# A change to a kernel

A Trainium2 kernel in raw Bass. Each change is traced through the code before it is run; then its result is given, and at the end why.

## The inputs

From the reference program:

~~~python
D_MODEL = 1024
BATCH = 1
SEQ = 1024
DEPTH = 1
D_MIX = D_MODEL
D_CONV = D_MIX // 2
CONV_GROUPS = 8
D_GLA = D_MIX - D_CONV
GLA_HEADS = 4
HEAD_V = D_GLA // GLA_HEADS
HEAD_K = HEAD_V // 2
D_GLA_K = GLA_HEADS * HEAD_K
GATE_RANK = 16
GATE_NORMALIZER = 16.0
CHUNK = 64
D_FF = 2816
CONV_WIDTH = 3
EPS = 1e-6
SPLIT_SIZES = (D_CONV, D_CONV, D_CONV,
               D_GLA_K, D_GLA_K, D_GLA, D_GLA,
               GATE_RANK, GATE_RANK)
D_IN = sum(SPLIT_SIZES)
N_MIXERS = 2
RMS_EPS = 1e-6
MLA_HEADS = 8
QK_NOPE_DIM = 128
QK_ROPE_DIM = 64
V_HEAD_DIM = 128
Q_LORA_RANK = 384
KV_LORA_RANK = 256
ROPE_THETA = 10000.0
Q_BLOCK = 128
MLA_WIDTH = MLA_HEADS * V_HEAD_DIM
MLA_QK_DIM = QK_NOPE_DIM + QK_ROPE_DIM
MLA_IN_WIDTH = Q_LORA_RANK + KV_LORA_RANK + QK_ROPE_DIM + MLA_WIDTH
HYENA_WIDTH = D_MODEL
HYENA_ORDER = 2
SHORT_CONV = 3
POS_EMB_DIM = 33
POS_BANDS = (POS_EMB_DIM - 1) // 2
FILTER_HIDDEN = 64
N_DIRS = 2
DECAY_TARGET = 1e-2
FAST_DECAY_PCT = 0.3
def setup_inputs(seed=0):
    out = dict(first_inputs(seed))
    for name, value in second_inputs(seed + 1).items():
        if name != "x":
            out[name + "_2"] = value
    return out
def setup_inputs(seed=0):
    import zlib
    import numpy as np
    out = dict(_drawn_inputs(seed))
    spreads = {}
    factors = {'gate_bias_fwd': 4.613,
     'gate_bias_bwd': 4.299,
     'l0_norm_2': 8.0,
     'l0_q_norm_2': 8.0,
     'l0_kv_norm_2': 8.0,
     'final_norm_2': 5.9}
    for name, (base, spread) in spreads.items():
        noise = np.random.default_rng([zlib.crc32(name.encode()), seed]).standard_normal(out[name].shape)
        drawn = base * np.exp(spread * noise) if base else spread * noise
        out[name] = jnp.asarray(drawn.astype(out[name].dtype))
    for name, factor in factors.items():
        out[name] = (out[name] * factor).astype(out[name].dtype)
    return out
~~~

## The kernel

This version passes the check below. Parts that the changes do not touch are left out, as marked.

~~~python
from contextlib import ExitStack
import concourse.bass as bass
from concourse import mybir
ACT = mybir.ActivationFunctionType
ALU = mybir.AluOpType
AX = mybir.AxisListType
F32 = mybir.dt.float32
F32R = mybir.dt.float32r
U8 = mybir.dt.uint8
P = 128
T = 1024
HT = 512
D = 1024
KT = D // P
# ... lines 15 to 20 left out
DMA = 16
EPS = 1e-6
MH = 8
ROPE = 64
QR, KVR = 384, 256
QT, KVT = QR // P, KVR // P
CT = QT + KVT
SOFT = (P + ROPE) ** -0.5
RING = 3
STG = 2
U_CONV = 13
U_OUT = 25
U_FF = 33
U_LOOP = U_FF + 4
U_L0 = 99
# ... lines 36 to 41 stand in the diff
C_BIAS = C_HN + 1
C_CA = C_BIAS + HEADS
C_CF = C_CA + 12
C_LOW = C_CF + 6 * FT
NC = C_LOW + 1
def block_kernel(nc, xT, w_units, cols, w_gate, cos_t, sin_t, ident_t, mask_t, outT):
    ctx = ExitStack()
    with ctx:
        def sem(name):
            return ctx.enter_context(nc.semaphore(name))
# ... lines 52 to 70 left out
        root = sb("root", [P, T])
        sq = sb("sq", [P, 2, T])
# ... lines 73 to 81 left out
        ch, gspill = over(("ch", [P, CT, T], F32R), ("gspill", [P, 3, T], F32))
# ... lines 83 to 103 left out
        kph, kpl, cost, sint, cl, cq, acc = over(
# ... lines 105 to 114 left out
        def slot(n):
            return psum[:, 2 * n:2 * n + 2, :].rearrange("p a b -> p (a b)")
# ... lines 117 to 126 left out
        w_high, w_split = sem("w_high"), sem("w_split")
# ... lines 128 to 131 left out
        h_hi, h_lo, sq_ready, sq_used = sem("h_hi"), sem("h_lo"), sem("sq_ready"), sem("sq_used")
        root_ready, rstd_ready, evac = sem("root_ready"), sem("rstd_ready"), sem("evac")
# ... lines 134 to 140 left out
        kout_ready = sem("kout_ready")
        kt_done, vt_done, kot_ready, vv_ready = sem("kt_done"), sem("vt_done"), sem("kot_ready"), sem("vv_ready")
        kv_done, state_step, sc_done, sc_masked = sem("kv_done"), sem("state_step"), sem("sc_done"), sem("sc_masked")
# ... lines 144 to 150 stand in the diff
        down_done, down_evac = sem("down_done"), sem("down_evac")
        rope_in, rope_part, kp_sum, kp_hi, kp_lo = sem("rope_in"), sem("rope_part"), sem("kp_sum"), sem("kp_hi"), sem("kp_lo")
        csq_ready, cacc_step, csum_done, c_root, c_rstd = sem("csq_ready"), sem("cacc_step"), sem("csum_done"), sem("c_root"), sem("c_rstd")
        c_norm, c_hi, c_lo = sem("c_norm"), sem("c_hi"), sem("c_lo")
        gate_silu, gate_out = sem("gate_silu"), [sem(f"gate_out{j}") for j in range(3)]
# ... lines 156 to 166 left out
        def wait(eng, s, v):
            if not isinstance(v, int) or v > 0:
                eng.wait_ge(s, v)
        PIECES = (
            ((1, 0, "N1", 6), (2, 0, "R1", 7), (2, 1, "V0", 7), (3, 0, "V1", 6), (3, 1, "K0", 7), (4, 0, "V2", 6),
             (4, 1, "K1", 7), (5, 0, "V3", 6), (5, 1, "N0", 7), (6, 0, "R0", 7)),
            ((1, 0, "N1", 6), (2, 0, "R1", 7), (3, 0, "K0", 6), (4, 0, "K1", 7), (5, 0, "N0", 6), (6, 0, "R0", 7)))
        AHEAD = ("K0", "K1", "N0", "R0")
        PAIR = len(PIECES[0]) + len(PIECES[1])
        def pieces(pair, par, step, place, last):
            base, found = pair * PAIR + (len(AHEAD) + len(PIECES[0]) * par), []
            for j, (at, where, kind, bk) in enumerate(PIECES[par]):
                if (at, where) == (step, place) and not (last and par and kind in AHEAD):
# ... lines 180 to 185 stand in the diff
        @block.sync
        def _(sync):
            def load(u, s, reuse):
                if reuse is not None:
                    sync.wait_ge(w_split, reuse)
# ... lines 191 to 196 left out
            before, main = (U_OUT + RING) // STG, (NU - STG) // STG
            with sync.Fori(0, before) as i:
# ... lines 199 to 227 left out
        def _(pool):
# ... lines 229 to 237 left out
            def split(u, s, slot_, loaded, used):
# ... lines 239 to 241 left out
                pool.tensor_tensor(wh[:, slot_], wstage[:, s], ones[:, :].unsqueeze(1).to_broadcast([P, 8, P]),
                                   ALU.mult).then_inc(w_high, 1)
                pool.wait_ge(w_high, u + 1)
                pool.tensor_tensor(wl[:, slot_], wstage[:, s], wh[:, slot_].bitcast(F32),
                                   ALU.subtract).then_inc(w_split, 1)
            def split_one(u):
                split(u, u % STG, u % RING, DMA * (u // STG + 1), u - RING + 1 if u >= RING else None)
            def split_six(i):
                for j in range(6):
                    split(i * 6 + j, j % STG, j % RING, i * (3 * DMA) + DMA * (j // STG + 1),
                          i * 6 + (j - RING + 1))
# ... lines 253 to 258 left out
            for h in range(1, HEADS):
# ... lines 260 to 263 left out
                pool.wait_ge(*((w_split, U_OUT + RING) if h == 1 else (ki_ready, h)))
# ... lines 265 to 270 left out
                pool.tensor_tensor(ko[:, :], kd[:, :], ko[:, :], ALU.mult).then_inc(kout_ready, 1)
                ki = (qk0, qk1)[h % 2][:, 1, :]
                pool.wait_ge(exp_k, h + 1)
                pool.tensor_tensor(ki, kd[:, :], ki, ALU.mult).then_inc(ki_ready, 1)
            for h in range(HEADS):
                pool.wait_ge(yb_hi, h + 1)
                pool.tensor_tensor(ybl[:, h, :], tys[h % 2][:, :], ybh[:, h, :].bitcast(F32),
# ... lines 278 to 284 stand in the diff
            pool.wait_ge(half_rstd, 5)
            for k in range(KT):
                pool.wait_ge(y_scaled, k + 1)
                pool.tensor_tensor(y3[:, k, 0:HT], y3[:, k, 0:HT], rstd[:, 0:HT], ALU.mult).then_inc(fin_half, 1)
        @block.tensor
        def _(pe):
            SPLIT = ((wh, 0), (wh, 1), (wl, 0))
            def products(out, wslot, b, x, xk, start, stop):
                for n, (w, part) in enumerate(SPLIT):
# ... lines 294 to 298 left out
            def unit(out, wslot, x):
                for k in range(KT):
                    mm = products(out, wslot, k, x, k, k == 0, k == KT - 1)
                mm.then_inc(unit_done, 1)
            def first_units(wslots, n):
                for k in range(KT):
                    pe.wait_ge(h_lo, n * KT + k + 1)
                    for j, wslot in enumerate(wslots):
# ... lines 307 to 314 stand in the diff
                    mm = pe.matmul(out[:, t], ones[:, :], x[:, t], start=start, stop=stop)
                return mm
            def sum_half(half, n):
                pe.matmul(bank(n), ones[:, :], root[:, half * HT:half * HT + HT], start=True,
# ... lines 319 to 328 stand in the diff
                            pe.wait_ge(evac, 1)
# ... lines 330 to 336 stand in the diff
            for g in range(HEADS):
                pe.wait_ge(evac, 11 + g)
                for half in range(2):
# ... lines 340 to 342 left out
            with pe.Fori(0, 4) as j:
                for r in range(3):
                    pe.wait_ge(w_split, j * 3 + (U_CONV + r + 1))
                    pe.wait_ge(evac, j * 3 + (15 + r))
                    unit(slot((17 + r) % 3), (U_CONV + r) % RING, H)
            def gla_turn(h):
# ... lines 349 to 351 left out
                else:
                    pe.wait_ge(evac, 29)
# ... lines 354 to 395 left out
            def gla_norm(h):
                pe.wait_ge(osq_ready, h + 1)
                sums(slot(0), sq[:, 0, :]).then_inc(osum_done, 1)
            Y = [((yah, yal), k) for k in range(4)] + [((ybh, ybl), k) for k in range(4)]
            def out_unit(m, ks=range(KT)):
                pe.wait_ge(w_split, m + (U_OUT + 1))
                pe.wait_ge(evac, m + 27)
# ... lines 403 to 434 left out
            pe.wait_ge(w_split, U_FF)
            pe.wait_ge(evac, 27 + KT - 1)
            for half in range(2):
                t = slice(half * HT, half * HT + HT)
                for k, (x, xk) in enumerate(Y):
# ... lines 440 to 442 left out
                    for n, (w, part) in enumerate(SPLIT):
                        mm = pe.matmul(bank(4 + half), w[:, (U_FF - 1) % RING, k, :], x[part][:, xk, t],
                                       start=k == 0 and n == 0, stop=k == KT - 1 and n == 2)
# ... lines 446 to 460 stand in the diff
                for m in range(KT):
                    if not isinstance(groups, int) or groups or m >= 2:
                        pe.wait_ge(down_evac, groups * KT + (m - 1))
                    for kk in range(2):
                        mm = products(slot(2 + m % 2), (wslot + kk) % RING, m, (ah, al), 2 * buf + kk,
# ... lines 466 to 470 left out
            def ff_group(i, d, first):
                base = i * 12 + (U_LOOP + 6 * d)
                for j in range(4):
                    pe.wait_ge(w_split, base + (j + 1))
                    pe.wait_ge(up_evac, j + 1 if first and j < 2 else i * 8 + (4 * (1 + d) + j - 1))
# ... lines 476 to 482 left out
            pe.wait_ge(w_split, U_L0)
            pe.wait_ge(a_lo, 22)
            for half in range(2):
                t = slice(half * HT, half * HT + HT)
                for m in range(KT):
# ... lines 488 to 493 left out
                    for kk in range(2):
                        for n, (w, part) in enumerate(SPLIT):
                            mm = pe.matmul(bank(4 + m % 4), w[:, (U_LOOP + 60 + kk) % RING, m, :],
# ... lines 497 to 499 left out
                        mm.then_inc(down_done, 1)
                    else:
# ... lines 502 to 532 stand in the diff
                t = slice(half * HT, half * HT + HT)
                for n, k in enumerate(tiles):
                    for m, (w, x) in enumerate(((wh, ch), (wh, cl), (wl, ch))):
                        mm = pe.matmul(out, w[:, wslot, b0 + n, :], x[:, k, t], start=n == 0 and m == 0,
                                       stop=n == len(tiles) - 1 and m == 2)
                return mm
            def piece(number, kind, bk, out_before, pair, par):
                ahead = kind in AHEAD
# ... lines 541 to 547 stand in the diff
                    mm = project(bank(bk), u % RING, 2 * QT, (QT, QT + 1), half)
                elif kind[0] == "N":
                    mm = project(bank(bk), u % RING, 0, range(QT), half)
                elif kind[0] == "R":
                    mm = project(bank(bk), u % RING, QT, range(QT), half)
                else:
                    for n in range(2):
                        tok = slice((2 * half + n) * P, (2 * half + n + 1) * P)
                        for k in range(KVT):
                            for m, (x, w) in enumerate(((ch, wh), (cl, wh), (ch, wl))):
                                mm = pe.matmul(bank(bk)[:, 2 * P * n:2 * P * n + 2 * P], x[:, QT + k, tok],
                                               w[:, u % RING, 2 * k:2 * k + 2, :],
                                               start=k == 0 and m == 0, stop=k == KVT - 1 and m == 2)
                mm.then_inc(piece_done, 1)
# ... lines 562 to 593 left out
            def head_pair(pair, first, last):
                for par in range(2):
                    for n in range(8):
                        scores(pair, par, n)
                        before = (pair, 0) if par else (pair - 1, 1)
                        for todo_piece in pieces(pair, par, n, 0, last):
                            piece(*todo_piece, pair, par)
                        if n == 2 and not (first and par == 0):
# ... lines 602 to 605 left out
                            turn(pair, par, n - 2)
                        elif not (first and par == 0):
                            turn(*before, n + 6)
# ... lines 609 to 615 stand in the diff
            head_pair(3, False, True)
            def last_products(m, k, halves=(0, 1)):
                for n in range(3):
                    w, part = SPLIT[n]
                    for half in halves:
                        t = slice(half * HT, half * HT + HT)
                        mm = pe.matmul(slot(m % 3)[:, t], w[:, (U_LAST + m) % RING, k, :], head_parts(k)[part][:, t],
                                       start=k == 0 and n == 0, stop=k == KT - 1 and n == 2)
                return mm
            def first_heads(m, ks):
                pe.wait_ge(w_split, U_LAST + m + 1)
# ... lines 627 to 645 left out
            for m in range(2, KT - 1):
                pe.wait_ge(w_split, U_LAST + m + 1)
                if m >= 3:
                    pe.wait_ge(evac, 51 + m - 2)
# ... lines 650 to 652 left out
            pe.wait_ge(w_split, NU)
            pe.wait_ge(evac, 51 + KT - 3)
# ... lines 655 to 664 left out
        def _(act):
            act.dma_start(col[:, :], cols).then_inc(col_in, DMA)
            for k in range(KT):
                act.dma_start(xin[:, k, :], xT[k]).then_inc(x_in[k], DMA)
            act.dma_start(wg[:, :, :], w_gate).then_inc(const_in, DMA)
            act.dma_start(idn[:, :], ident_t).then_inc(const_in, DMA)
# ... lines 671 to 679 stand in the diff
                act.wait_ge(half_sum, count)
                take_root(root[:, half * HT:half * HT + HT], bank(n), D, None, half_root)
            act.wait_ge(col_in, DMA)
# ... lines 683 to 689 stand in the diff
                for j in range(3):
                    act.wait_ge(evac, i * 3 + (j + 2))
                    if j == 2:
# ... lines 693 to 695 left out
            with act.Fori(0, 4) as i:
                spills(i)
            act.wait_ge(rstd_ready, 1)
            for g in range(HEADS):
                z = sq[:, g % 2, :]
                act.wait_ge(evac, 14 + g)
                if g:
                    act.wait_ge(la_ready, g)
                act.activation(root[:, :], z, ACT.Abs).then_inc(gate_fn, 1)
                act.wait_ge(gate_fn, 3 * g + 1)
                act.activation(root[:, :], root[:, :], ACT.Exp, scale=-1.0).then_inc(gate_fn, 1)
                act.wait_ge(gate_fn, 3 * g + 2)
                act.activation(root[:, :], root[:, :], ACT.Ln, bias=1.0).then_inc(gate_fn, 1)
# ... lines 709 to 731 left out
            def decay_k(h):
                act.wait_ge(*((sc_done, 2 * (h - 1)) if h >= 2 else (unit_done, U_OUT)))
                act.activation((qk0, qk1)[h % 2][:, 1, :], cum[:, h, :], ACT.Exp, scale=-1 / 16).then_inc(exp_k, 1)
            def decay_q(h):
                act.wait_ge(*((o_done, h - 1) if h >= 2 else (unit_done, U_OUT)))
# ... lines 737 to 754 left out
            for h in range(HEADS):
# ... lines 756 to 762 left out
                act.activation(sq[:, 0, :], slot(0), ACT.Square).then_inc(osq_ready, 1)
# ... lines 764 to 773 left out
            def out_tile(m, b):
                act.wait_ge(unit_done, m + (U_OUT + 1))
# ... lines 776 to 778 left out
                act.activation(sq[:, b % 2, :], slot((b + 1) % 3), ACT.Square).then_inc(evac, 1)
# ... lines 780 to 782 left out
            for half in range(2):
                t = slice(half * HT, half * HT + HT)
                act.wait_ge(*((unit_done, U_FF) if half else (half_done, 1)))
# ... lines 786 to 788 left out
                act.activation(sq[:, 1, t], bank(4 + half), ACT.Square).then_inc(evac if half else half_tile, 1)
                half_roots(half, 6 + half, half + 1)
            def residual(n, gain, source, dest):
                for k in range(KT):
                    act.wait_ge(res_ready, (n - 1) * KT + k + 1)
                    act.dma_start(dest[k], yo[:, k, :]).then_inc(res_out, DMA)
# ... lines 795 to 801 stand in the diff
                act.wait_ge(tap_sum, p * 6 + 3)
                act.activation(cc[:, 0, :], cc[:, 0, :], ACT.Silu).then_inc(act_silu, 1)
                act.wait_ge(a_mul, p + 1)
# ... lines 805 to 807 left out
            def ff_group(i, d, first):
                for j in range(2):
                    if not first:
# ... lines 811 to 814 left out
            with act.Fori(1, 5) as i:
# ... lines 816 to 820 left out
            for half in range(2):
                t = slice(half * HT, half * HT + HT)
                for m in range(KT):
# ... lines 824 to 829 left out
                    act.activation(sq[:, m % 2, t], yo[:, m, t], ACT.Square).then_inc(fsq_ready, 1)
# ... lines 831 to 835 left out
            act.activation(kph[:, :], root[:, :], ACT.Copy).then_inc(kp_hi, 1)
            for n in range(CT):
                act.wait_ge(evac, 39 + n)
                if n >= 2:
                    act.wait_ge(cacc_step, n - 1)
                act.activation(sq[:, n % 2, :], cq[:, n, :], ACT.Square).then_inc(csq_ready, 1)
            def gate_tile(m, r):
                act.wait_ge(evac, m + 44)
                act.activation(gspill[:, r, :], gspill[:, r, :], ACT.Silu).then_inc(gate_silu, 1)
                act.wait_ge(gate_silu, m + 1)
# ... lines 846 to 855 stand in the diff
                        act.wait_ge(res_out, 2 * KT * DMA)
# ... lines 857 to 864 stand in the diff
                    act.wait_ge(qp_sum, pair * 4 + (2 * par + g + (3 if kind in AHEAD else 1)))
                    act.activation(qhi[:, :], rope[:, 0, :], ACT.Copy).then_inc(qp_hi, 1)
                    return
                act.wait_ge(piece_done, number + 1)
                half = int(kind[1])
                if kind[0] == "K":
                    out = knh[:, 1 - par, half * HT:half * HT + HT]
                elif kind[0] == "N":
                    out = qnh[:, half, :]
                else:
                    out = vh[:, 2 * half:2 * half + 2, :].rearrange("p a b -> p (a b)")
                act.activation(out, bank(bk), ACT.Copy).then_inc(piece_hi, 1)
# ... lines 877 to 896 left out
            def load_head(k):
# ... lines 898 to 902 left out
                act.dma_start(sq[:, k % 2, :], heads[k]).then_inc(o_in[k % 2], DMA)
            def head_high(k):
                act.wait_ge(o_in[k % 2], DMA * (k // 2 + 1))
                act.activation(head_parts(k)[0], sq[:, k % 2, :], ACT.Copy).then_inc(oh_ready, 1)
# ... lines 907 to 910 left out
            def head_pair(pair, first, last):
                for par in range(2):
                    before = (pair, 0) if par else (pair - 1, 1)
                    for n in range(8):
# ... lines 915 to 940 left out
                        if last and par and n >= 3:
                            if n == 3:
                                act.wait_ge(piece_done, 4 * PAIR)
                            if n >= 4:
# ... lines 945 to 951 stand in the diff
            head_pair(3, False, True)
            normalise(3, 1, 7)
# ... lines 954 to 959 left out
            for g in range(2):
                t = slice(g * HT, g * HT + HT)
                act.wait_ge(og_ready, 2 * MH - 1 + g)
                act.activation(head_parts(7)[0][:, t], root[:, t], ACT.Copy).then_inc(oh_ready, 1)
# ... lines 964 to 966 left out
            for m in range(KT - 1):
                act.wait_ge(evac, 52 + m)
                if m >= 2:
                    act.wait_ge(facc_step, m - 1)
                act.activation(sq[:, m % 2, :], y3[:, m, :], ACT.Square).then_inc(fsq_ready, 1)
                act.activation(y3[:, m, :], y3[:, m, :], ACT.Copy,
                               scale=col[:, C_FIN + m:C_FIN + m + 1]).then_inc(y_scaled, 1)
            for half in range(2):
                t = slice(half * HT, half * HT + HT)
                act.wait_ge(evac, 51 + KT + half)
                act.wait_ge(facc_step, KT - 2)
                act.activation(sq[:, (KT - 1) % 2, t], y3[:, KT - 1, t], ACT.Square).then_inc(fsq_ready, 1)
# ... lines 979 to 986 left out
        def _(dve):
            f32 = lambda ap: ap.bitcast(F32)
            def inverse(n):
                dve.wait_ge(root_ready, n)
                dve.reciprocal(rstd[:, :], root[:, :]).then_inc(rstd_ready, 1)
                dve.wait_ge(rstd_ready, n)
            def half_inverse(half, count):
                dve.wait_ge(half_root, count)
                t = slice(half * HT, half * HT + HT)
                dve.reciprocal(rstd[:, t], root[:, t]).then_inc(half_rstd, 1)
            def low_of(src, gain, n, k):
                dve.wait_ge(h_hi, n * KT + k + 1)
                dve.scalar_tensor_tensor(hl[:, k, :], src, col[:, gain + k:gain + k + 1], f32(hh[:, k, :]),
                                         ALU.mult, ALU.subtract).then_inc(h_lo, 1)
            def scaled(out, src, signal):
# ... lines 1002 to 1007 stand in the diff
                                rstd[:, 0:2 * P].rearrange("p (a b) -> p a b", a=2)).then_inc(mask_set, 1)
            dve.wait_ge(mask_set, 4)
            inverse(1)
            dve.wait_ge(unit_done, 1)
            scaled(lr[:, :], slot(0)[0:32, :], evac)
            dve.memset(prod[:, 0:1], 0.0)
            dve.memset(prod[:, T + 1:T + 2], 0.0).then_inc(pad_set, 1)
            def spills(i):
                for j in range(3):
                    dve.wait_ge(unit_done, i * 3 + (j + 2))
                    if not isinstance(i, int):
                        dve.wait_ge(spilled[j], i * DMA)
                    scaled(spill[:, j, :], slot((1 + j) % 3), evac)
# ... lines 1021 to 1024 left out
            for g in range(HEADS):
                z = sq[:, g % 2, :]
                dve.wait_ge(gate_done, g + 1)
                dve.tensor_scalar(z, slot((13 + g) % 3), col[:, C_BIAS + g:C_BIAS + g + 1], None,
                                  ALU.add).then_inc(evac, 1)
                dve.wait_ge(gate_fn, 3 * g + 3)
                dve.scalar_tensor_tensor(z, z, 0.0, root[:, :], ALU.min, ALU.subtract).then_inc(la_ready, 1)
                dve.wait_ge(la_ready, g + 1)
                dve.tensor_tensor_scan(cum[0:CH, g, :], m01[0:CH, :], z[0:CH, :], 0.0, ALU.mult,
                                       ALU.add).then_inc(cum_ready, 1)
                dve.tensor_tensor_scan(cum[CH:P, g, ::-1], m01[CH:P, ::-1], z[CH:P, ::-1], 0.0, ALU.mult,
                                       ALU.add).then_inc(cum_ready, 1)
            dve.wait_ge(pad_set, 1)
            with dve.Fori(0, 4) as j:
# ... lines 1039 to 1043 left out
                dve.wait_ge(evac, j * 3 + 19)
                dve.tensor_tensor(prod[:, 1:T + 1], prod[:, 1:T + 1], gc[:, :], ALU.mult).then_inc(prod_ready, 1)
                dve.wait_ge(prod_ready, j + 1)
                dve.wait_ge(conv_mid, j + 1)
                dve.scalar_tensor_tensor(conv[:, :], prod[:, 0:T], tap(0), conv[:, :], ALU.mult,
                                         ALU.add).then_inc(conv_sum, 1)
                dve.wait_ge(conv_sum, j * 3 + 1)
                dve.scalar_tensor_tensor(conv[:, :], prod[:, 2:T + 2], tap(2), conv[:, :], ALU.mult,
                                         ALU.add).then_inc(conv_sum, 1)
                dve.wait_ge(unit_done, j * 3 + (U_CONV + 3))
                scaled(gb[:, :], slot(1), evac)
                dve.wait_ge(evac, j * 3 + 20)
                dve.wait_ge(conv_sum, j * 3 + 2)
                dve.tensor_tensor(conv[:, :], conv[:, :], gb[:, :], ALU.mult).then_inc(conv_sum, 1)
# ... lines 1058 to 1061 left out
            dve.wait_ge(unit_done, U_OUT)
# ... lines 1063 to 1067 left out
            def queries(h):
# ... lines 1069 to 1071 left out
                dve.scalar_tensor_tensor(qi, qd[:, :], CH ** -0.5, qi, ALU.mult, ALU.mult).then_inc(qi_ready, 1)
            def first_keys():
# ... lines 1074 to 1081 left out
                dve.tensor_tensor(ko[:, :], kd[:, :], ko[:, :], ALU.mult).then_inc(kout_ready, 1)
                dve.wait_ge(exp_k, 1)
                dve.tensor_tensor(qk0[:, 1, :], kd[:, :], qk0[:, 1, :], ALU.mult).then_inc(ki_ready, 1)
            def masked(h, s):
# ... lines 1086 to 1092 left out
                dve.tensor_tensor(sc[:, s * HT:(s + 1) * HT], scf[:, :], scb[:, :], ALU.add).then_inc(sc_ready, 1)
            def states(h):
# ... lines 1095 to 1098 left out
                for n in range(NCH - 1):
                    for way, rows, c, to in ((0, slice(0, CH), n, n + 1),
# ... lines 1101 to 1103 left out
                        dve.scalar_tensor_tensor(spv[rows, to, :], spv[rows, c, :],
                                                 dec[rows, h % 2, c:c + 1], chunk_kv(c)[rows, :], ALU.mult,
                                                 ALU.add).then_inc(state_step, 1)
            def head_norm(h):
                out = tys[h % 2][:, :]
                dve.wait_ge(oroot, h + 1)
                dve.reciprocal(root[:, :], root[:, :]).then_inc(o_norm, 1)
                dve.wait_ge(o_norm, 3 * h + 1)
                dve.tensor_tensor(out, out, root[:, :], ALU.mult).then_inc(o_norm, 1)
                dve.wait_ge(o_norm, 3 * h + 2)
                dve.wait_ge(g_in, DMA * (h + 1))
                dve.scalar_tensor_tensor(out, out, col[:, C_HN:C_HN + 1], sgo[:, :], ALU.mult,
                                         ALU.mult).then_inc(o_norm, 1)
# ... lines 1117 to 1128 left out
            def add_squares(out, src, m, signal, count):
                if m == 0:
                    dve.tensor_copy(out, src).then_inc(signal, 1)
                else:
                    dve.wait_ge(signal, count)
                    dve.tensor_tensor(out, out, src, ALU.add).then_inc(signal, 1)
            for m in range(KT - 1):
                dve.wait_ge(evac, 30 + m)
                add_squares(root[:, :], sq[:, m % 2, :], m, acc_step, m)
            dve.wait_ge(acc_step, KT - 1)
            for half in range(2):
                t = slice(half * HT, half * HT + HT)
                dve.wait_ge(*((evac, 37) if half else (half_tile, 1)))
                dve.tensor_tensor(root[:, t], root[:, t], sq[:, 1, t], ALU.add).then_inc(acc_step, 1)
                half_inverse(half, 1 + half)
            def residual(n, post, gain):
                for k in range(KT + 1):
                    if k < KT:
                        c = (n - 1) * KT + k
                        dve.scalar_tensor_tensor(yo[:, k, :], yo[:, k, :], col[:, post + k:post + k + 1],
                                                 rstd[:, :], ALU.mult, ALU.mult).then_inc(res_scaled, 1)
                        dve.wait_ge(res_scaled, c + 1)
                        dve.wait_ge(xr_in[k % 2], DMA * (4 * (n - 1) + k // 2 + 1))
                        dve.tensor_tensor(yo[:, k, :], yo[:, k, :], xr[:, k % 2, :],
                                          ALU.add).then_inc(res_ready, 1)
# ... lines 1154 to 1164 left out
            def ff_pair(p, b, base, between, first=0):
                tap = lambda s, n: col[:, bass.ds(p * 6 + (C_CF + 3 * s + n), 1)]
                for s in range(2):
# ... lines 1168 to 1170 left out
                    dve.tensor_scalar(cc[:, s, :], uu[:, s, 1:T + 1], tap(s, 1), None, ALU.mult).then_inc(tap_sum, 1)
                    if s:
                        between(0)
                    for n in (0, 2):
                        dve.wait_ge(tap_sum, p * 6 + (3 * s + n // 2 + 1))
                        dve.scalar_tensor_tensor(cc[:, s, :], uu[:, s, n:n + T], tap(s, n), cc[:, s, :], ALU.mult,
                                                 ALU.add).then_inc(tap_sum, 1)
# ... lines 1178 to 1180 left out
                dve.tensor_tensor(cc[:, 1, :], cc[:, 1, :], cc[:, 0, :], ALU.mult).then_inc(a_mul, 1)
# ... lines 1182 to 1187 left out
            def down(base, groups, m):
# ... lines 1189 to 1192 left out
                dve.tensor_tensor(yo[:, m, :], yo[:, m, :], slot(2 + m % 2), ALU.add).then_inc(down_evac, 1)
# ... lines 1194 to 1203 left out
            def last_squares(c):
# ... lines 1205 to 1207 left out
                if m:
                    dve.wait_ge(acc_step, KT + 1 + c)
                    dve.tensor_tensor(root[:, t], root[:, t], sq[:, m % 2, t], ALU.add).then_inc(acc_step, 1)
                else:
                    dve.tensor_copy(root[:, t], sq[:, 0, t]).then_inc(acc_step, 1)
            for c in range(2 * KT):
# ... lines 1214 to 1217 left out
                else:
                    dve.wait_ge(unit_done, U_L0)
                dve.tensor_tensor(yo[:, m, t], yo[:, m, t], bank(4 + m % 4), ALU.add).then_inc(down_evac, 1)
# ... lines 1221 to 1229 left out
            def rotate(src, cosv, sinv, out, tmp, parts, count, signal, mid):
                dve.tensor_tensor(out, src, cosv, ALU.mult).then_inc(mid, 1)
                dve.tensor_tensor(tmp[0:64, :], src[64:P, :], sinv[64:P, :], ALU.mult)
                dve.tensor_tensor(tmp[64:P, :], src[0:64, :], sinv[0:64, :], ALU.mult).then_inc(parts, 1)
                dve.wait_ge(parts, count)
                dve.tensor_tensor(out, out, tmp, ALU.add).then_inc(signal, 1)
            dve.wait_ge(rope_in, 2 * DMA)
            dve.wait_ge(unit_done, U_L0 + 1)
            scaled(acc[:, :], slot(0), evac)
            dve.wait_ge(evac, 38)
            rotate(acc[:, :], cost[:, :], sint[:, :], root[:, :], sq[:, 0, :], rope_part, 1, kp_sum, qp_part)
            dve.wait_ge(kp_hi, 1)
            dve.tensor_tensor(kpl[:, :], root[:, :], f32(kph[:, :]), ALU.subtract).then_inc(kp_lo, 1)
# ... lines 1243 to 1274 stand in the diff
                dve.tensor_tensor(dst, src, f32(high_), ALU.subtract).then_inc(signal, 1)
            def piece(number, kind, bk, out_before, pair, par):
                half = int(kind[1])
                if kind[0] == "R":
                    t = slice(half * HT, half * HT + HT)
                    c = pair * 4 + (2 * par + half + (3 if kind in AHEAD else 1))
                    dve.wait_ge(piece_done, number + 1)
                    rotate(bank(bk), cost[:, t], sint[:, t], rope[:, 0, :], rope[:, 1, :], piece_out, number + 1,
                           qp_sum, qp_part)
                    dve.wait_ge(qp_hi, c)
                    dve.wait_ge(qp_sum, c)
                    dve.scalar_tensor_tensor(qps[:, half, :], f32(qhi[:, :]), col[:, C_LOW:C_LOW + 1],
                                             rope[:, 0, :], ALU.mult, ALU.add).then_inc(qp_lo, 1)
                    return
                if kind[0] == "K":
                    part = slice(half * HT, half * HT + HT)
                    out, high = knl[:, 1 - par, part], knh[:, 1 - par, part]
                elif kind[0] == "N":
                    out, high = qnl[:, half, :], qnh[:, half, :]
                else:
                    out, high = (x[:, 2 * half:2 * half + 2, :].rearrange("p a b -> p (a b)") for x in (vl, vh))
                low(out, bank(bk), high, plain(number, pair, par, kind), piece_hi, piece_out)
# ... lines 1297 to 1302 left out
            def maxima(pair, par, n):
# ... lines 1304 to 1307 left out
                dve.tensor_scalar(stat[:, n % 4, 1:2], stat[:, n % 4, 0:1], -SOFT, None,
                                  ALU.mult).then_inc(s_bias, 1)
            def inverse_sum(pair, par, n):
                c = pair * 16 + (8 * par + n)
                dve.wait_ge(s_exp, c + 1)
                dve.reciprocal(stat[:, n % 4, 3:4], stat[:, n % 4, 2:3]).then_inc(s_inv, 1)
# ... lines 1314 to 1317 left out
            def gated(pair, par, g):
# ... lines 1319 to 1322 left out
                dve.tensor_tensor(root[:, t], bank(6), rstd[:, t], ALU.mult).then_inc(og_ready, 1)
            def head_pair(pair, first, last):
                for par in range(2):
                    before = (pair, 0) if par else (pair - 1, 1)
                    for n in range(8):
                        maxima(pair, par, n)
                        for todo_piece in pieces(pair, par, n, 0, last):
                            piece(*todo_piece, pair, par)
                        if n == 2 and not (first and par == 0):
# ... lines 1332 to 1336 left out
                        elif not (first and par == 0):
                            turned(*before, n + 6)
                        for todo_piece in pieces(pair, par, n, 1, last):
                            piece(*todo_piece, pair, par)
                        inverse_sum(pair, par, n)
                        if last and par and n >= 3:
                            head_low(n - 3)
# ... lines 1344 to 1350 stand in the diff
            head_pair(3, False, True)
            turned(3, 1, 6)
            head_low(5)
            turned(3, 1, 7)
            head_low(6)
            for g in range(2):
# ... lines 1357 to 1359 left out
                low(head_parts(7)[1][:, t], root[:, t], head_parts(7)[0][:, t], MH + g, oh_ready, ol_ready)
            for m in range(KT - 1):
                dve.wait_ge(unit_done, U_LAST + m + 1)
                dve.wait_ge(res_in[m], DMA)
                dve.tensor_tensor(y3[:, m, :], slot(m % 3), res[:, m, :], ALU.add).then_inc(evac, 1)
# ... lines 1365 to 1367 left out
            for half in range(2):
                t = slice(half * HT, half * HT + HT)
                dve.wait_ge(half_done, half + 2)
                dve.tensor_tensor(y3[:, KT - 1, t], slot((KT - 1) % 3)[:, t], res[:, KT - 1, t],
                                  ALU.add).then_inc(evac, 1)
                dve.wait_ge(fsq_ready, 3 * KT + half)
                dve.wait_ge(facc_step, KT - 1)
                dve.tensor_tensor(root[:, t], root[:, t], sq[:, (KT - 1) % 2, t], ALU.add).then_inc(facc_step, 1)
                half_inverse(half, 5 + half)
            dve.wait_ge(half_rstd, 6)
            for k in range(KT):
                dve.wait_ge(y_scaled, k + 1 if k < KT - 1 else KT + 1)
                dve.tensor_tensor(y3[:, k, HT:T], y3[:, k, HT:T], rstd[:, HT:T], ALU.mult).then_inc(fin_ready, 1)
# ... lines 1381 to 1442 left out
def _tables(np):
    inv = (1.0 / (np.float32(10000.0) ** (np.arange(0, ROPE, 2, dtype=np.float32) / np.float32(ROPE)))).astype(np.float32)
# ... lines 1445 to 1473 left out
~~~

## The check

Each version is built for the chip and then run in the instruction-level simulator with its race detector on. The run must end, and the outputs must be finite and agree with the reference within bounds. A version can fail by a data race, a semaphore race, a deadlock, NaN or inf, wrong values, a read of memory that it has not written, or a refusal by the build. The simulator fills memory that was never written with NaN and refuses most reads of bytes that still belong to an earlier tile.

## Change 1, to the kernel above

~~~diff
--- before.py
+++ after.py
@@ -36,6 +36,7 @@
 U_ATT = 113
 U_LAST = 125
 NU = 133
+L0_SLOTS = (0, 1, 2, 3, 0, 1, 2, 3, 0, 1, 2, 0, 1, 2)
 C_PRE, C_POST, C_FPRE, C_FPOST, C_L0, C_FIN = (KT * n for n in range(6))
 C_CN = 6 * KT
 C_HN = C_CN + CT
@@ -144,7 +145,7 @@
         sc_ready, o_done, osq_ready, osum_done = sem("sc_ready"), sem("o_done"), sem("osq_ready"), sem("osum_done")
         oroot, o_norm, yb_hi, yb_lo = sem("oroot"), sem("o_norm"), sem("yb_hi"), sem("yb_lo")
         acc_step, half_sum, half_root, half_rstd = sem("acc_step"), sem("half_sum"), sem("half_root"), sem("half_rstd")
-        half_tile = sem("half_tile")
+        half_tile, norm_sum = sem("half_tile"), sem("norm_sum")
         xr_in, res_scaled, res_ready, res_out = [sem("xr_in0"), sem("xr_in1")], sem("res_scaled"), sem("res_ready"), sem("res_out")
         yo_zero, up_evac, tap_sum = sem("yo_zero"), sem("up_evac"), sem("tap_sum")
         act_silu, a_mul, a_hi, a_lo = sem("act_silu"), sem("a_mul"), sem("a_hi"), sem("a_lo")
@@ -180,6 +181,8 @@
                     before = max((k + 1 for k in range(j) if PIECES[par][k][3] == bk), default=bk - 7)
                     found.append((base + j, kind, bk, base + before))
             return found
+        def first_banks(number):
+            return 6 + number % 2, number - 1
         def out_of_6(pair, par, step):
             last = max(j for j, p in enumerate(PIECES[par]) if p[0] <= step and p[3] == 6)
             return pair * PAIR + (len(AHEAD) + len(PIECES[0]) * par) + last + 1
@@ -278,7 +281,18 @@
                                    ALU.subtract).then_inc(yb_lo, 1)
             for u in range(U_OUT + RING, (U_OUT // 6 + 1) * 6):
                 split_one(u)
-            with pool.Fori(U_OUT // 6 + 1, NU // 6) as i:
+            def add_tiles(n):
+                for k in range(1, KT):
+                    pool.wait_ge(sq_ready, n * KT + k + 1)
+                    pool.tensor_tensor(root[:, :], root[:, :], sq[:, k % 2, :], ALU.add).then_inc(sq_used, 1)
+                    pool.wait_ge(sq_used, n * (KT - 1) + k)
+            for u in range((U_OUT // 6 + 1) * 6, U_FF + RING):
+                split_one(u)
+            add_tiles(1)
+            with pool.Fori((U_FF + RING) // 6, (U_L0 + RING) // 6) as i:
+                split_six(i)
+            add_tiles(2)
+            with pool.Fori((U_L0 + RING) // 6, NU // 6) as i:
                 split_six(i)
             for u in range(NU // 6 * 6, NU):
                 split_one(u)
@@ -307,8 +321,8 @@
                         mm = products(slot(j), wslot, k, (hh, hl), k, k == 0, k == KT - 1)
                         if k == KT - 1:
                             mm.then_inc(unit_done, 1)
-                    pe.wait_ge(sq_ready, n * KT + k + 1)
-                    sums(slot(3), sq[:, k % 2, :], k == 0, k == KT - 1).then_inc(sq_used, 1)
+                pe.wait_ge(sq_used, (n + 1) * (KT - 1))
+                sums(slot(3), root[:, :]).then_inc(norm_sum, 1)
             def sums(out, x, start=True, stop=True):
                 for half in range(2):
                     t = slice(half * HT, half * HT + HT)
@@ -319,10 +333,10 @@
                           stop=True).then_inc(half_sum, 1)
             H = (hh, hl)
             pe.wait_ge(ones_set, 1)
-            pe.wait_ge(w_split, 1)
-            first_units((0,), 0)
-            def spilled_units(i):
-                for j in range(3):
+            pe.wait_ge(w_split, 2)
+            first_units((0, 1), 0)
+            def spilled_units(i, first=0):
+                for j in range(first, 3):
                     pe.wait_ge(w_split, i * 3 + (j + 2))
                     if isinstance(i, int):
                         if j == 2:
@@ -330,7 +344,7 @@
                     else:
                         pe.wait_ge(evac, i * 3 + (j - 1))
                     unit(slot((1 + j) % 3), (1 + j) % 3, H)
-            spilled_units(0)
+            spilled_units(0, 1)
             with pe.Fori(1, 4) as i:
                 spilled_units(i)
             pe.wait_ge(const_in, 3 * DMA)
@@ -446,15 +460,13 @@
                 mm.then_inc(unit_done if half else half_done, 1)
             pe.wait_ge(acc_step, KT + 1)
             sum_half(1, 7)
-            pe.wait_ge(w_split, U_FF + 2)
+            pe.wait_ge(w_split, U_FF + 3)
             pe.wait_ge(evac, 37)
             pe.wait_ge(half_root, 2)
-            first_units((U_FF % RING, (U_FF + 1) % RING), 1)
-            for j in range(2, 4):
-                pe.wait_ge(w_split, U_FF + j + 1)
-                if j == 3:
-                    pe.wait_ge(root_ready, 2)
-                unit(slot(j), (U_FF + j) % RING, H)
+            first_units([(U_FF + j) % RING for j in range(3)], 1)
+            pe.wait_ge(w_split, U_FF + 4)
+            pe.wait_ge(root_ready, 2)
+            unit(slot(3), (U_FF + 3) % RING, H)
             def down(base, buf, groups, wslot=(U_LOOP + 4) % RING):
                 pe.wait_ge(w_split, base + 2)
                 pe.wait_ge(a_lo, groups * 2 + 2)
@@ -502,31 +514,25 @@
                         mm.then_inc(unit_done, 2)
             pe.wait_ge(acc_step, 3 * KT + 1)
             sum_half(1, 1)
-            pe.wait_ge(w_split, U_L0 + 2)
+            pe.wait_ge(w_split, U_L0 + 3)
             pe.wait_ge(up_evac, 44)
             pe.wait_ge(half_root, 4)
-            first_units((0, 1), 2)
-            for j in range(2, 6):
+            first_units((0, 1, 2), 2)
+            for j in range(3, len(L0_SLOTS)):
                 pe.wait_ge(w_split, U_L0 + j + 1)
-                if j >= 3:
-                    pe.wait_ge(evac, 37 + j - 2)
-                unit(slot(j % 3), j % RING, H)
-            def gate_unit(m, r):
-                pe.wait_ge(w_split, m + (U_L0 + 7))
-                pe.wait_ge(evac, m + 41)
-                unit(slot(r), r, H)
-            pe.wait_ge(root_ready, 3)
-            for m in range(2):
-                gate_unit(m, m)
-            for n in range(2):
-                pe.wait_ge(cacc_step, (QT, CT)[n])
-                if n:
-                    pe.wait_ge(c_root, 1)
-                sums(slot(3), acc[:, :]).then_inc(csum_done, 1)
-            with pe.Fori(0, 2) as i:
-                for r in range(3):
-                    gate_unit(i * 3 + (2 + r), (2 + r) % 3)
-            pe.wait_ge(evac, 51)
+                if j == 3:
+                    pe.wait_ge(root_ready, 3)
+                else:
+                    pe.wait_ge(evac, 38 + max(n for n in range(j) if L0_SLOTS[n] == L0_SLOTS[j]))
+                unit(slot(L0_SLOTS[j]), j % RING, H)
+                if j in (8, 9):
+                    if j == 8:
+                        pe.wait_ge(evac, 45)
+                    else:
+                        pe.wait_ge(c_root, 1)
+                    pe.wait_ge(cacc_step, (QT, CT)[j - 8])
+                    sums(slot(3), (acc, root)[j - 8][:, :]).then_inc(csum_done, 1)
+            pe.wait_ge(c_root, 2)
             pe.wait_ge(c_lo, CT)
             pe.wait_ge(kp_lo, 1)
             def project(out, wslot, b0, tiles, half):
@@ -541,7 +547,7 @@
                 u = U_ATT + (1 if kind[0] == "V" else (2, 3)[par] if ahead else 2 * par)
                 pe.wait_ge(w_split, pair * 3 + (u + 1))
                 wait(pe, piece_out, out_before)
-                if bk == 6:
+                if bk == 6 and not (isinstance(pair, int) and pair < 0):
                     wait(pe, og_ready, pair * 4 + (2 * par - (1 if kind == "N1" else 0)))
                 half = int(kind[1])
                 if kind[0] == "K":
@@ -609,7 +615,8 @@
                         for todo_piece in pieces(pair, par, n, 1, last):
                             piece(*todo_piece, pair, par)
             for number, kind in enumerate(AHEAD):
-                piece(number, kind, 7, number, -1, 1)
+                piece(number, kind, *first_banks(number), -1, 1)
+            pe.wait_ge(evac, 51)
             head_pair(0, True, False)
             with pe.Fori(1, 3) as pair:
                 head_pair(pair, False, False)
@@ -671,9 +678,9 @@
             act.dma_start(rstd[:, 0:2 * P], mask_t).then_inc(const_in, DMA)
             def high_and_square(src, gain, n, k):
                 act.activation(hh[:, k, :], src, ACT.Copy, scale=col[:, gain + k:gain + k + 1]).then_inc(h_hi, 1)
-                if n * KT + k >= 2:
-                    act.wait_ge(sq_used, n * KT + k - 1)
-                act.activation(sq[:, k % 2, :], src, ACT.Square).then_inc(sq_ready, 1)
+                if k >= 3:
+                    act.wait_ge(sq_used, n * (KT - 1) + k - 2)
+                act.activation(sq[:, k % 2, :] if k else root[:, :], src, ACT.Square).then_inc(sq_ready, 1)
             def take_root(out, src, count, done, signal):
                 act.activation(out, src, ACT.Sqrt, bias=epsc[:, :], scale=1.0 / count).then_inc(signal, 1)
             def half_roots(half, n, count):
@@ -683,7 +690,7 @@
             for k in range(KT):
                 act.wait_ge(x_in[k], DMA)
                 high_and_square(xin[:, k, :], C_PRE, 0, k)
-            act.wait_ge(sq_used, KT)
+            act.wait_ge(norm_sum, 1)
             act.wait_ge(ones_set, 1)
             take_root(root[:, :], slot(3), D, None, root_ready)
             def spills(i):
@@ -795,7 +802,7 @@
                     if k + 2 < KT:
                         act.dma_start(xr[:, k % 2, :], source[k + 2]).then_inc(xr_in[k % 2], DMA)
                     high_and_square(yo[:, k, :], gain, n, k)
-                act.wait_ge(sq_used, (n + 1) * KT)
+                act.wait_ge(norm_sum, n + 1)
                 take_root(root[:, :], slot(3), D, None, root_ready)
             residual(1, C_FPRE, xT, resid1)
             def ff_pair(p, b):
@@ -846,10 +853,7 @@
                 act.dma_start(gates[m], gspill[:, r, :]).then_inc(gate_out[r], DMA)
             for n in range(2):
                 act.wait_ge(csum_done, n + 1)
-                act.wait_ge(kp_lo, 1)
-                if n:
-                    act.wait_ge(c_norm, QT)
-                take_root(root[:, :], slot(3), (QR, KVR)[n], None, c_root)
+                take_root((acc, root)[n][:, :], slot(3), (QR, KVR)[n], None, c_root)
                 for k in (range(QT), range(QT, CT))[n]:
                     act.wait_ge(c_norm, k + 1)
                     if k == 0:
@@ -857,8 +861,6 @@
                     act.activation(ch[:, k, :], cq[:, k, :], ACT.Copy).then_inc(c_hi, 1)
             for m in range(KT):
                 gate_tile(m, m % 3)
-            for j, s in enumerate(gate_out):
-                act.wait_ge(s, (3, 3, 2)[j] * DMA)
             def piece(number, kind, bk, out_before, pair, par):
                 if kind[0] == "R":
                     g = int(kind[1])
@@ -945,7 +947,10 @@
                                 load_head(n - 2)
                             head_high(n - 3)
             for number, kind in enumerate(AHEAD):
-                piece(number, kind, 7, number, -1, 1)
+                if kind == "N0":
+                    for j, gate_stored in enumerate(gate_out):
+                        act.wait_ge(gate_stored, (3, 3, 2)[j] * DMA)
+                piece(number, kind, *first_banks(number), -1, 1)
             head_pair(0, True, False)
             with act.Fori(1, 3) as pair:
                 head_pair(pair, False, False)
@@ -1002,6 +1007,10 @@
                 dve.tensor_tensor(out, src, rstd[0:out.shape[0], :], ALU.mult).then_inc(signal, 1)
             for k in range(KT):
                 low_of(xin[:, k, :], C_PRE, 0, k)
+                if k:
+                    dve.wait_ge(sq_ready, k + 1)
+                    dve.tensor_tensor(root[:, :], root[:, :], sq[:, k % 2, :], ALU.add).then_inc(sq_used, 1)
+                    dve.wait_ge(sq_used, k)
             dve.wait_ge(const_in, 3 * DMA)
             for n in range(4):
                 dve.tensor_copy(mask[:, :, n * P:(n + 1) * P],
@@ -1243,32 +1252,35 @@
             dve.wait_ge(kp_lo, 1)
             for n in range(CT):
                 dve.wait_ge(unit_done, U_L0 + n + 2)
-                scaled(cq[:, n, :], slot((1 + n) % 3), evac)
+                scaled(cq[:, n, :], slot(L0_SLOTS[1 + n]), evac)
                 dve.wait_ge(csq_ready, n + 1)
+                total = (acc if n < QT else root)[:, :]
                 if n in (0, QT):
-                    if n:
-                        dve.wait_ge(csum_done, 1)
-                    dve.tensor_copy(acc[:, :], sq[:, n % 2, :]).then_inc(cacc_step, 1)
+                    dve.tensor_copy(total, sq[:, n % 2, :]).then_inc(cacc_step, 1)
                 else:
                     dve.wait_ge(cacc_step, n)
-                    dve.tensor_tensor(acc[:, :], acc[:, :], sq[:, n % 2, :], ALU.add).then_inc(cacc_step, 1)
+                    dve.tensor_tensor(total, total, sq[:, n % 2, :], ALU.add).then_inc(cacc_step, 1)
             def gate_tile(m):
                 dve.wait_ge(unit_done, U_L0 + 7 + m)
                 if m >= 3:
                     dve.wait_ge(gate_out[m % 3], DMA * (m // 3))
-                scaled(gspill[:, m % 3, :], slot(m % 3), evac)
+                scaled(gspill[:, m % 3, :], slot(L0_SLOTS[6 + m]), evac)
             dve.wait_ge(res_out, 2 * KT * DMA)
+            gate_tile(0)
+            gate_tile(1)
             for n in range(2):
-                gate_tile(n)
                 dve.wait_ge(c_root, n + 1)
-                dve.reciprocal(root[:, :], root[:, :]).then_inc(c_rstd, 1)
+                inv = (acc, root)[n][:, :]
+                dve.reciprocal(inv, inv).then_inc(c_rstd, 1)
                 dve.wait_ge(c_rstd, n + 1)
                 for k in (range(QT), range(QT, CT))[n]:
                     dve.scalar_tensor_tensor(cq[:, k, :], cq[:, k, :], col[:, C_CN + k:C_CN + k + 1],
-                                             root[:, :], ALU.mult, ALU.mult).then_inc(c_norm, 1)
+                                             inv, ALU.mult, ALU.mult).then_inc(c_norm, 1)
                     dve.wait_ge(c_hi, k + 1)
                     dve.tensor_tensor(cl[:, k, :], cq[:, k, :], f32(ch[:, k, :]), ALU.subtract).then_inc(c_lo, 1)
-            for m in range(2, KT):
+                if n == 0:
+                    gate_tile(2)
+            for m in range(3, KT):
                 gate_tile(m)
             def low(dst, src, high_, count, wait, signal):
                 dve.wait_ge(wait, count)
@@ -1344,7 +1356,7 @@
             def head_low(k):
                 low(head_parts(k)[1], sq[:, k % 2, :], head_parts(k)[0], k + 1, oh_ready, ol_ready)
             for number, kind in enumerate(AHEAD):
-                piece(number, kind, 7, number, -1, 1)
+                piece(number, kind, *first_banks(number), -1, 1)
             head_pair(0, True, False)
             with dve.Fori(1, 3) as pair:
                 head_pair(pair, False, False)
~~~

### Trace

1. The hunks in order.
- `L0_SLOTS`: a 13-entry table of PSUM slots, indices 0 to 12.
- New semaphore `norm_sum`.
- `first_banks(number)`: banks 6, 7, 6, 7, `out_before = number - 1`.
- Pool: `add_tiles(1)`, `add_tiles(2)` sum `sq` into `root`; the split loop is cut in three.
- PE `first_units`: one `sums(slot(3), root)` per norm, increments `norm_sum`; 2, 3 and 3 units in the three calls.
- PE L0 block: `for j in range(3, len(L0_SLOTS))` replaces units 2 to 5 and the 8 gate units; `csum_done` sums read `acc` and `root`; `evac 51` moves after the AHEAD pieces.
- PE `piece`: the `og_ready` wait is skipped for `pair < 0`.
- ACT: the k = 0 square goes to `root`; new `sq_used` counts; `norm_sum` waits; `take_root` into `(acc, root)[n]`; `gate_out` waits move before piece N0.
- DVE: adds for norm 0; `slot(L0_SLOTS[1 + n])`, `slot(L0_SLOTS[6 + m])`; second sum in `root`; gate tiles reordered.

2. Build-time indices into `L0_SLOTS`. The tuple is (0,1,2,3), (0,1,2,3), (0,1,2), (0,1,2): 4 + 4 + 3 + 3 = 14 by groups. Counting the printed text: 0,1,2,3,0,1,2,3,0,1,2,0,1,2 gives positions 0 to 13, so 14 entries, and the "13" of step 1 is corrected. The passing code agrees: `U_ATT - U_L0 = 113 - 99 = 14` units. DVE `gate_tile(7)` reads `L0_SLOTS[13] = 2`, in range. The `max(...)` for j = 4 to 13 always finds an earlier n with the same slot.

3. Pool split order. `U_OUT // 6 + 1 = 5`. `split_one` runs 28, 29, then 30 to 35. `Fori(6, 17)` covers 36 to 101, `Fori(17, 22)` covers 102 to 131, then 132. No unit is lost. Operands of `add_tiles` are SBUF fp32, legal for GpSimd.

4. Can `add_tiles(1)` block a split that it depends on? It needs `sq_ready` 10 to 16, which depend on unit 32 and the residual, all before split 36. PE waits `w_split >= 36` (units 33 to 35 in ring slots 0, 1, 2), issued before `add_tiles(1)`. Split 35 needs `used = 33`, met by `unit_done = U_FF`. PE then waits `sq_used >= 14`, given by the Pool; then `w_split >= 37`, split 36 with `used = 34`, given at k = 7 of `first_units`. For norm 2: split 101 needs `used = 99`, reached by the last down products (`then_inc(unit_done, 2)`); `sq_used >= 21` follows; split 102 needs 100. The chain has no cycle.

5. `sq_used` counts. Norm n adds k = 1 to 7, leaving `7n + k`. ACT at k = 3 writes `sq[:, 1]`, last read by add k = 1, and waits `7n + 1`. At k = 7 it waits `7n + 5`, the add of k = 5. The add of k waits `sq_ready >= 8n + k + 1`, which covers the k = 0 write of `root`. The Pool's read after its own write is closed by `pool.wait_ge(sq_used, n * (KT - 1) + k)`. DVE gives counts 1 to 7, the Pool 8 to 21, separated by the whole mixer.

6. New write of `root` at k = 0, and of `sq` at k = 1, 2 with no `sq_used` wait. In `residual`, ACT first waits `res_ready`. Earlier readers of `root` are `sum_half` on PE and `half_inverse` on DVE: ACT waited `half_sum`, and DVE waits on `half_rstd` inside `half_inverse` are not printed, but the residual reads `rstd`, and `res_ready` is raised by later DVE instructions. The Trainium skill, "PSUM — Partial Sum Buffer", states that the VectorE queue is strict FIFO. The line between `half_inverse` and `residual` is left out. The `sq` readers (`acc_step` adds) precede `half_sum` in the chain.

7. `take_root(root, slot(3))` now overwrites what PE read. `act.wait_ge(norm_sum, n + 1)` orders both the read of `root` and the write of slot 3. `dve inverse` waits `root_ready`.

8. Start: `first_units((0, 1), 0)` writes slots 0, 1 with `unit_done` 1, 2. `spilled_units(0, 1)` runs j = 1 (slot 2), j = 2 (slot 0, `evac >= 1`). DVE spill j waits `unit_done >= j + 2`; numbering is preserved. At FF, slot 2 (banks 4, 5) is now written in `first_units`, behind `evac >= 37`, the last Square of bank 5. At L0, slot 2 follows `acc_step >= 25`, which follows the `down_evac` reads of banks 4 to 7 through the squares.

9. L0 slots. Unit n is evacuated as `evac = 38 + n` (unit 0 gives 38, unit 13 gives 51); DVE order stays cq 1 to 5, gates 0 to 7. j = 3: slot 3, `root_ready >= 3`. j = 4: slot 0, `evac 38`. j = 7: slot 3, `evac 41`. j = 8: slot 0, `evac 42`. j = 11: slot 0, `evac 46`. j = 13: slot 2, `evac 48`. DVE cq n reads `L0_SLOTS[1 + n]` = 1, 2, 3, 0, 1 and gates read 2, 3, 0, 1, 2, 0, 1, 2, matching units 1 to 13.

10. The c sums. After j = 8, `evac >= 45` frees slot 3 (unit 7, gate 1); DVE issues gates 0, 1 before `c_root`. `cacc_step >= 3` covers `acc`. After j = 9, `c_root >= 1` frees slot 3 and `cacc_step >= 5` covers `root`. Unit 9 needs `evac 43`. Unit 10 needs `evac 44`. Unit 11 needs 46, gate 2, issued after n = 0. Unit 12 needs 47, gate 3, after n = 1, which needs only `csum_done 2`. Gate 3 waits `gate_out[0]`, issued by ACT after its n = 1 loop. No cycle.

11. Removed `act.wait_ge(kp_lo, 1)` and `c_norm QT`. The DVE copy into `root` at n = 3 follows `dve.wait_ge(kp_lo, 1)`, itself behind `kp_hi`. `take_root` into `acc` follows `csum_done 1`; into `root`, `csum_done 2`. The two buffers are now separate, so the `c_norm` wait guards nothing.

12. AHEAD pieces without `evac 51`. They write banks 6, 7, slot 3, which no gate unit after 7 uses; `pe.wait_ge(c_root, 2)` covers the last read. K0 bank 6 and K1 bank 7 wait nothing (-1, 0); N0 waits `piece_out >= 1`, R0 `>= 2`. Later defaults: first bank 6 piece waits `base - 1 = 3` (N0), first bank 7 piece `base = 4` (R0). Both fit.

13. Moved `gate_out` waits. ACT now writes `knh` in K0 and K1 before the gate DMAs finish reading `gspill`, and DVE writes `knl`. DVE has issued all gate tiles by then; ACT has waited `evac 51` in `gate_tile(7)`. Whether `knh` or `knl` overlay `gspill` is in the `over(...)` lines, left out. The same holds for the `rope` and `qhi` buffers, written only after N0's position on ACT; DVE's `rotate` for R0 follows its N0 piece, which waits `piece_hi` behind the gate waits.

14. Weighing. Counts, slots and ring order close on printed lines in steps 3 to 12, and no printed line shows a fault. The riskiest new access with printed lines is the PE write of slot 3 by the first c sum, closed by `pe.wait_ge(evac, 45)`; the open points are the overlay of step 13 and the unprinted line of step 6, both of which would surface as a data race. The forecast is a pass.

Verdict before the run: it passes the check (chance of passing: 72 in 100).

### Result

The version passed the check.

## Why change 1 passed

A near version deadlocked:

~~~text
DeadlockException: Deadlock detected!
simulate(): machine quiescent with 8 timeline(s) still parked — deadlock:
  Core 0: PE waits for DVE, DVE waits for PE.
  The program has branches, so an instruction said to be still to come may never run.
  Core 0: PE is stuck at I-3988 (EventSemaphore, just before kernel.py:329): evac (Sem125) is 42 and must be >= 45. DVE I-9134 (TensorTensor, kernel.py:1010) would add 1, but comes 1 instruction after I-9132, where DVE is stuck; 17 more instructions would add to it.
[cut]
~~~

From that version to this one (the hunks that bear on the fault; 2 others are left out):

~~~diff
--- before.py
+++ after.py
@@ -532,5 +532,5 @@
                         pe.wait_ge(c_root, 1)
                     pe.wait_ge(cacc_step, (QT, CT)[j - 8])
-                    sums(slot(3), acc[:, :]).then_inc(csum_done, 1)
+                    sums(slot(3), (acc, root)[j - 8][:, :]).then_inc(csum_done, 1)
             pe.wait_ge(c_root, 2)
             pe.wait_ge(c_lo, CT)
@@ -1258,11 +1255,10 @@
                 scaled(cq[:, n, :], slot(L0_SLOTS[1 + n]), evac)
                 dve.wait_ge(csq_ready, n + 1)
+                total = (acc if n < QT else root)[:, :]
                 if n in (0, QT):
-                    if n:
-                        dve.wait_ge(csum_done, 1)
-                    dve.tensor_copy(acc[:, :], sq[:, n % 2, :]).then_inc(cacc_step, 1)
+                    dve.tensor_copy(total, sq[:, n % 2, :]).then_inc(cacc_step, 1)
                 else:
                     dve.wait_ge(cacc_step, n)
-                    dve.tensor_tensor(acc[:, :], acc[:, :], sq[:, n % 2, :], ALU.add).then_inc(cacc_step, 1)
+                    dve.tensor_tensor(total, total, sq[:, n % 2, :], ALU.add).then_inc(cacc_step, 1)
             def gate_tile(m):
                 dve.wait_ge(unit_done, U_L0 + 7 + m)
~~~

The weak place is the first c sum, which the change moves behind `pe.wait_ge(evac, 45)` at j = 8. Unit n is evacuated as `evac = 38 + n`, so 45 needs cq tiles 0 to 4 (39 to 43) and gates 0 and 1 (44, 45) from DVE before PE can raise `csum_done`.

In the near version both sums shared `acc`, so DVE at n = 3 ran `dve.wait_ge(csum_done, 1)` before its copy. It had just raised `evac` to 39 + 3 = 42, the value in the message: "evac (Sem125) is 42 and must be >= 45". DVE's next increment, `scaled(cq[:, n, :], ...)` for n = 4, lies behind that wait; the message says that DVE waits for PE, and the only other wait on PE between the two increments, `unit_done >= U_L0 + 6` (unit 5), is met once PE stands at j = 8, so DVE is held at the `csum_done` wait. In the original kernel the same wait was harmless: PE needed only `evac >= 42` (`m + 41`, m = 1) and `cacc_step >= 3` before the first sum.

The line that keeps it right is `total = (acc if n < QT else root)[:, :]`. The second sum no longer overwrites what PE has still to read, so the wait goes, and DVE reaches 45 needing from PE only units up to 7, issued before j = 8. The rule comes from the code and the message: no wait may precede an increment that its own producer needs before it can raise the count waited for.

The trace in hindsight. Step 10 decided it: DVE raises `evac` to 45 before it waits on `c_root`. It never named the removed `dve.wait_ge(csum_done, 1)`, whose removal is what opens that path; step 11 listed only the ACT waits. Step 1, "a 13-entry table", is false: 14 entries, corrected in step 2. Step 1, that the loop "replaces units 2 to 5", is also off: the loop starts at j = 3, and unit 2 moves into `first_units((0, 1, 2), 2)`. Step 6, "DVE waits on `half_rstd` inside `half_inverse` are not printed", is false: `half_inverse` is printed whole and waits only on `half_root`. Steps 6 and 13 rested on left-out lines; the run settles both for the race detector, which found no unordered access to `root` or `gspill`. The chip was not run.

To carry over. When a sum matmul is moved behind a higher count of a shared evacuation semaphore, list every wait that the evacuating engine passes before it reaches that count, and check that none of them needs the moved matmul's own increment, directly (`csum_done`) or through another engine (`c_root`).
